# Reworked Strassen–Winograd scheduling of the MLP: raw scratch for the first up-projection pair, and a new product order with in-place weight combinations for the down projection

A Trainium2 kernel in Tile, reviewed for correctness before it was run.

## The reference

~~~python
import jax, jax.numpy as jnp
from jax import lax
import numpy as np
D_MODEL = 1024
BATCH = 1
SEQ = 1024
DEPTH = 1
DEC_BATCH = 8
DEC_SEQ = 1
PAST_LEN = 4096
PAGE_SIZE = 128
POOL_WINDOWS = (2, 4, 8, 16)
POOL_GROUPS = len(POOL_WINDOWS)
POOL_GROUP_WIDTH = 128
POOL_WIDTH = POOL_GROUPS * POOL_GROUP_WIDTH
POOL_BUF = max(POOL_WINDOWS) - 1
N_HEADS = 8
N_KV_HEADS = 2
HEAD_DIM = 64
GROUP = N_HEADS // N_KV_HEADS
Q_WIDTH = N_HEADS * HEAD_DIM
KV_WIDTH = N_KV_HEADS * HEAD_DIM
WINDOW = 128
BLOCK = WINDOW
D_FF = ((8 * D_MODEL + 3 * 256 - 1) // (3 * 256)) * 256
IN_WIDTH = POOL_WIDTH + Q_WIDTH + 2 * KV_WIDTH + 2 * D_MODEL
EPS = 1e-6
NEG = -1e30
kernel_name = "gated_pool_swa_hybrid_step"
def rms_norm(x, g):
    xf = x.astype(jnp.float32)
    y = xf * lax.rsqrt(jnp.mean(xf * xf, axis=-1, keepdims=True) + EPS)
    return (y * g.astype(jnp.float32)).astype(x.dtype)
def split_in(h, w_in, q_norm, k_norm):
    z = h @ w_in
    idx = np.cumsum([POOL_WIDTH, Q_WIDTH, KV_WIDTH, KV_WIDTH, D_MODEL]).tolist()
    u, q, k, v, ga, gb = jnp.split(z, idx, axis=-1)
    lead = z.shape[:-1]
    q = rms_norm(q.reshape(*lead, N_HEADS, HEAD_DIM), q_norm)
    k = rms_norm(k.reshape(*lead, N_KV_HEADS, HEAD_DIM), k_norm)
    v = v.reshape(*lead, N_KV_HEADS, HEAD_DIM)
    return u, q, k, v, ga, gb
def pool_mix(u_ext, pos, mix_w, scale):
    n, _, c = u_ext.shape
    t = pos.shape[0]
    uf = u_ext.astype(jnp.float32)
    cs = jnp.concatenate([jnp.zeros((n, 1, c), jnp.float32), jnp.cumsum(uf, axis=1)], axis=1)
    end = cs[:, POOL_BUF + 1:]
    u_new = uf[:, POOL_BUF:]
    outs = []
    for g, w in enumerate(POOL_WINDOWS):
        sl = slice(g * POOL_GROUP_WIDTH, (g + 1) * POOL_GROUP_WIDTH)
        start = cs[:, POOL_BUF + 1 - w: POOL_BUF + 1 - w + t, sl]
        cnt = jnp.minimum(pos + 1, w).astype(jnp.float32)[None, :, None]
        outs.append((end[..., sl] - start) / cnt - u_new[..., sl])
    y = jnp.stack(outs, axis=2).astype(u_ext.dtype)
    y = jnp.einsum("ntgc,gcd->ntgd", y, mix_w).reshape(n, t, POOL_WIDTH)
    return y * scale
def sink_attention(q, k, v, mask, sinks):
    n, tq = q.shape[:2]
    qg = q.reshape(n, tq, N_KV_HEADS, GROUP, HEAD_DIM)
    s = jnp.einsum("nqkgd,nskd->nkgqs", qg, k).astype(jnp.float32) * (HEAD_DIM ** -0.5)
    s = jnp.where(mask, s, NEG)
    sink = sinks.astype(jnp.float32).reshape(N_KV_HEADS, GROUP)[None, :, :, None, None]
    m = jnp.maximum(jnp.max(s, axis=-1, keepdims=True), sink)
    p = jnp.exp(s - m)
    denom = jnp.sum(p, axis=-1, keepdims=True) + jnp.exp(sink - m)
    o = jnp.einsum("nkgqs,nskd->nqkgd", (p / denom).astype(v.dtype), v)
    return o.reshape(n, tq, Q_WIDTH)
def merge_branches(y_pool, y_attn, ga, gb, w_pool_proj, w_attn_proj, w_out):
    merged = jax.nn.sigmoid(ga) * (y_pool @ w_pool_proj) + jax.nn.sigmoid(gb) * (y_attn @ w_attn_proj)
    return merged @ w_out
def swiglu(h, w_gate, w_up, w_down):
    return (jax.nn.silu(h @ w_gate) * (h @ w_up)) @ w_down
def prompt_layer(x, w_buf, norm1, w_in, q_norm, k_norm, sinks, pool_mix_w, pool_scale,
                 w_pool_proj, w_attn_proj, w_out, norm2, w_gate, w_up, w_down):
    b, s, _ = x.shape
    h = rms_norm(x, norm1)
    u, q, k, v, ga, gb = split_in(h, w_in, q_norm, k_norm)
    pos = jnp.arange(s)
    u_ext = jnp.concatenate([jnp.zeros((b, POOL_BUF, POOL_WIDTH), u.dtype), u], axis=1)
    y_pool = pool_mix(u_ext, pos, pool_mix_w, pool_scale)
    nb = s // BLOCK
    qb = q.reshape(b * nb, BLOCK, N_HEADS, HEAD_DIM)
    def band(a):
        ab = a.reshape(b, nb, BLOCK, N_KV_HEADS, HEAD_DIM)
        prev = jnp.concatenate([jnp.zeros_like(ab[:, :1]), ab[:, :-1]], axis=1)
        return jnp.concatenate([prev, ab], axis=2).reshape(b * nb, 2 * BLOCK, N_KV_HEADS, HEAD_DIM)
    kk, vv = band(k), band(v)
    blk = jnp.arange(nb)[:, None]
    qpos = blk * BLOCK + jnp.arange(BLOCK)[None, :]
    kpos = (blk - 1) * BLOCK + jnp.arange(2 * BLOCK)[None, :]
    d = qpos[:, :, None] - kpos[:, None, :]
    mask = (kpos[:, None, :] >= 0) & (d >= 0) & (d <= WINDOW)
    mask = jnp.broadcast_to(mask[None], (b, nb, BLOCK, 2 * BLOCK)).reshape(b * nb, 1, 1, BLOCK, 2 * BLOCK)
    y_attn = sink_attention(qb, kk, vv, mask, sinks).reshape(b, s, Q_WIDTH)
    x = x + merge_branches(y_pool, y_attn, ga, gb, w_pool_proj, w_attn_proj, w_out)
    x = x + swiglu(rms_norm(x, norm2), w_gate, w_up, w_down)
    return x, k[:, s - w_buf:], v[:, s - w_buf:], u[:, s - POOL_BUF:]
def sample_layer(x, cache_k, cache_v, state_pool, norm1, w_in, q_norm, k_norm, sinks, pool_mix_w,
                 pool_scale, w_pool_proj, w_attn_proj, w_out, norm2, w_gate, w_up, w_down):
    _, t, _ = x.shape
    w_buf = cache_k.shape[1]
    h = rms_norm(x, norm1)
    u, q, k, v, ga, gb = split_in(h, w_in, q_norm, k_norm)
    pos = PAST_LEN + jnp.arange(t)
    u_ext = jnp.concatenate([state_pool, u], axis=1)
    y_pool = pool_mix(u_ext, pos, pool_mix_w, pool_scale)
    kk = jnp.concatenate([cache_k, k], axis=1)
    vv = jnp.concatenate([cache_v, v], axis=1)
    kpos = jnp.concatenate([PAST_LEN - w_buf + jnp.arange(w_buf), pos])
    d = pos[:, None] - kpos[None, :]
    mask = ((d >= 0) & (d <= WINDOW))[None, None, None]
    y_attn = sink_attention(q, kk, vv, mask, sinks)
    x = x + merge_branches(y_pool, y_attn, ga, gb, w_pool_proj, w_attn_proj, w_out)
    x = x + swiglu(rms_norm(x, norm2), w_gate, w_up, w_down)
    return x, kk[:, -w_buf:], vv[:, -w_buf:], u_ext[:, -POOL_BUF:]
def setup_inputs(seed: int = 0) -> dict:
    key = jax.random.key(seed)
    ks = jax.random.split(key, 20)
    w_buf = min(WINDOW, PAST_LEN)
    f32 = jnp.float32
    def nrm(k, shape, scale):
        return jax.random.normal(k, shape, f32) * scale
    return {
        "x_prompt": nrm(ks[0], (BATCH, SEQ, D_MODEL), 1.0),
        "x_sample": nrm(ks[1], (DEC_BATCH, DEC_SEQ, D_MODEL), 1.0),
        "cache_k": nrm(ks[2], (DEPTH, DEC_BATCH, w_buf, N_KV_HEADS, HEAD_DIM), 1.0),
        "cache_v": nrm(ks[3], (DEPTH, DEC_BATCH, w_buf, N_KV_HEADS, HEAD_DIM), 1.0),
        "state_pool": nrm(ks[4], (DEPTH, DEC_BATCH, POOL_BUF, POOL_WIDTH), 1.0),
        "norm1": 1.0 + nrm(ks[5], (DEPTH, D_MODEL), 0.05),
        "w_in": nrm(ks[6], (DEPTH, D_MODEL, IN_WIDTH), D_MODEL ** -0.5),
        "q_norm": 1.0 + nrm(ks[7], (DEPTH, HEAD_DIM), 0.05),
        "k_norm": 1.0 + nrm(ks[8], (DEPTH, HEAD_DIM), 0.05),
        "sinks": nrm(ks[9], (DEPTH, N_HEADS), 0.5),
        "pool_mix_w": nrm(ks[10], (DEPTH, POOL_GROUPS, POOL_GROUP_WIDTH, POOL_GROUP_WIDTH), POOL_GROUP_WIDTH ** -0.5),
        "pool_scale": 1.0 + nrm(ks[11], (DEPTH, POOL_WIDTH), 0.1),
        "w_pool_proj": nrm(ks[12], (DEPTH, POOL_WIDTH, D_MODEL), POOL_WIDTH ** -0.5),
        "w_attn_proj": nrm(ks[13], (DEPTH, Q_WIDTH, D_MODEL), Q_WIDTH ** -0.5),
        "w_out": nrm(ks[14], (DEPTH, D_MODEL, D_MODEL), D_MODEL ** -0.5),
        "norm2": 1.0 + nrm(ks[15], (DEPTH, D_MODEL), 0.05),
        "w_gate": nrm(ks[16], (DEPTH, D_MODEL, D_FF), D_MODEL ** -0.5),
        "w_up": nrm(ks[17], (DEPTH, D_MODEL, D_FF), D_MODEL ** -0.5),
        "w_down": nrm(ks[18], (DEPTH, D_FF, D_MODEL), D_FF ** -0.5),
    }
def reference(x_prompt, x_sample, cache_k, cache_v, state_pool, norm1, w_in, q_norm, k_norm, sinks,
              pool_mix_w, pool_scale, w_pool_proj, w_attn_proj, w_out, norm2, w_gate, w_up, w_down):
    w_buf = cache_k.shape[2]
    xp, xs = x_prompt, x_sample
    kp, vp, pp, ksn, vsn, psn = [], [], [], [], [], []
    for l in range(DEPTH):
        shared = (norm1[l], w_in[l], q_norm[l], k_norm[l], sinks[l], pool_mix_w[l], pool_scale[l],
                  w_pool_proj[l], w_attn_proj[l], w_out[l], norm2[l], w_gate[l], w_up[l], w_down[l])
        xp, k_l, v_l, p_l = prompt_layer(xp, w_buf, *shared)
        xs, ks_l, vs_l, ps_l = sample_layer(xs, cache_k[l], cache_v[l], state_pool[l], *shared)
        kp.append(k_l); vp.append(v_l); pp.append(p_l)
        ksn.append(ks_l); vsn.append(vs_l); psn.append(ps_l)
    return (xp, xs, jnp.stack(kp), jnp.stack(vp), jnp.stack(pp), jnp.stack(ksn), jnp.stack(vsn), jnp.stack(psn))
_drawn_inputs = setup_inputs
def setup_inputs(seed=0):
    import zlib
    import numpy as np
    out = dict(_drawn_inputs(seed))
    spreads = {}
    factors = {'q_norm': 8.0, 'sinks': 31.828}
    for name, (base, spread) in spreads.items():
        noise = np.random.default_rng([zlib.crc32(name.encode()), seed]).standard_normal(out[name].shape)
        drawn = base * np.exp(spread * noise) if base else spread * noise
        out[name] = __import__('jax').numpy.asarray(drawn.astype(out[name].dtype))
    for name, factor in factors.items():
        out[name] = (out[name] * factor).astype(out[name].dtype)
    return out
~~~

## The kernel before

This version passed the check below.

Parts that the change does not touch are left out, as marked.

~~~python
from contextlib import ExitStack, contextmanager
import concourse.bass as bass
import concourse.tile as tile
from concourse import mybir
from concourse.masks import make_identity
F32 = mybir.dt.float32
F32R = mybir.dt.float32r
I32 = mybir.dt.int32
AF = mybir.ActivationFunctionType
ALU = mybir.AluOpType
AX = mybir.AxisListType
PSUM = bass.MemoryType.PSUM
DRAM = bass.MemoryType.DRAM
P = 128
NS = 8
SEQ = 1024
NT = NS + SEQ
KD = 8
D_FF = 2816
NF = D_FF // P
NEG = -1e30
EPS = 1e-6
CH = ((0, 264), (264, 384), (648, 384))
CB = ((0, 1), (2, 3, 4), (5, 6, 7))
_TC = dict(schedule_with_timeline_sim=True)
FILLS = (2, 2, 2) + (1,) * 12 + (2, 3, 7)
NFG = sum(FILLS) - 16
ORDER = (("g", 4), ("e", 0), ("g", 5), ("e", 1), ("g", 6), ("e", 2), ("b", 0), ("b", 1), ("e", 3), ("b", 2), ("b", 3),
         ("b", 4), ("b", 5), ("g", 7), ("b", 6), ("b", 7))
HALF = ((slice(0, 64), slice(64, 128)), (slice(64, 128), slice(0, 64)))
HT, NQ = NT // 2, NT // 4
def hybrid_step(tc, x_prompt, x_sample, cache_k, cache_v, state_pool, norm1, w_in, q_norm, k_norm, sinks,
# ... lines 33 to 36 left out
    V, A, G, T, SP = nc.vector, nc.scalar, nc.gpsimd, nc.tensor, nc.sync
    def pool(name, bufs=1, side="left", **kw):
        es = ExitStack()
        p = es.enter_context(tc.tile_pool(name=name, bufs=bufs, side=side, reuse_waits="tile", **kw))
        return p, es
    def psum_pool(name, bufs):
        es = ExitStack()
        p = es.enter_context(tc.tile_pool(name=name, bufs=bufs, space=PSUM, reuse_waits="tile"))
# ... lines 45 to 49 left out
    def t516(name):
        return tmp.tile([P, HT], F32, tag="t512", name=name)
    def t512(name):
        return t516(name)[:, :512]
    warm = const.tile([P, 1], F32, name="warm")
    V.memset(warm, 1.0)
    A.activation(warm, warm, AF.Square)
    ident = const.tile([P, P], F32, name="ident")
    make_identity(nc, ident)
    ones = const.tile([P, P], F32, name="ones")
    G.memset(ones, 1.0)
    bones = const.tile([P, P], F32, name="bones")
# ... lines 62 to 64 left out
    mask = const.tile([P, 384], F32, name="mask")
# ... lines 66 to 70 left out
    icnt = const.tile([P, 16], F32, name="icnt")
    for i in range(16):
        G.memset(icnt[:, i:i + 1], 1.0 / (i + 1))
    bm64 = const.tile([64, 8], F32, name="bm64")
# ... lines 75 to 79 left out
    sinkb = const.tile([P, 8], F32, name="sinkb")
    knb = const.tile([P, 64], F32, name="knb")
    sink64 = const.tile([64, 1], F32, name="sink64")
# ... lines 83 to 87 left out
    cols = const.tile([P, 22], F32, name="cols")
# ... lines 89 to 92 left out
    qn8 = const.tile([P, 1], F32, name="qn8")
    rq = const.tile([P, 8, 2, 4], F32, name="rq")
    ssq = const.tile([P, 8, 2, 4], F32, name="ssq")
    qks = const.tile([P, 5, NS], F32, name="qks")
    vst = const.tile([NS, P], F32, name="vst")
    def rsqrt(y, v, n, parts, e):
        a = const.tile([P, 40], F32, tag="rs_a", bufs=2, name="rs_a")[:parts, :n]
# ... lines 100 to 109 left out
    def rstd_of(ss, n, inv, name, parts=P, e=G):
        v = const.tile([P, 40], F32, tag="rs_v", bufs=2, name="rs_v")[:parts, :n]
        y = const.tile([P, 40], F32, tag="rs_y", bufs=3, name=name)[:parts, :n]
# ... lines 113 to 115 left out
    def wsplit(raw, nk, e=V, p=None, bufs=4):
        hi = (p or wp).tile([P, 4, P], F32R, tag="whi", bufs=bufs, name="whi")[:, :nk]
        lo = (p or wp).tile([P, 4, P], F32R, tag="wlo", bufs=bufs, name="wlo")[:, :nk]
# ... lines 119 to 121 left out
    def wraw(nk=4):
        return wp.tile([P, 4, P], F32, tag="wraw", bufs=3, name="wraw")[:, :nk]
    def wload(view, k0, k1, c0, e=V):
        us = []
        for k in range(k0, k1, 4):
# ... lines 127 to 147 left out
    def wsplit_q01(raws, j, e=V):
# ... lines 149 to 153 left out
        return [(hi[:, i], lo[:, i]) for i in range(8)]
    def wload_raw(view, c0):
        raw = unit(u1, "wr")[:, :1024].rearrange("p (k c) -> p k c", k=8)
        for k in (0, 4):
            SP.dma_start(raw[:, k:k + 4], view[:, k:k + 4, c0:c0 + P])
        return raw
    def wsplit2(raw, e=V):
        r = []
        for k in (0, 4):
# ... lines 163 to 171 left out
    def mm(ps, ws, rhs):
        n = len(ws)
        for k, (wh, wl) in enumerate(ws):
# ... lines 175 to 177 left out
            T.matmul(ps, lhsT=wl, rhs=xh, start=False, stop=(k == n - 1))
    def split(hi, lo, src, e=V):
        A.copy(hi, src)
        e.tensor_sub(lo, src, hi.bitcast(F32))
# ... lines 182 to 188 left out
    xscr = scr.tile([P, KD, NT], F32, name="xscr")
# ... lines 190 to 206 left out
    def unit(p, name, dt=F32):
        return p.tile([P, NT], dt, tag="u", name=name)
    ps1, ps1_es = psum_pool("ps1", 8)
    def bank(name):
        return ps1.tile([P, 512], F32, tag="ps", name=name)
    hTh = [unit(u1, f"hTh{k}", F32R) for k in range(KD)]
    hTl = [unit(u1, f"hTl{k}", F32R) for k in range(KD)]
    QA, QB = [], []
# ... lines 215 to 221 left out
    VV = kvp.tile([P, 8, 4, 64], F32R, name="VV")
# ... lines 223 to 240 left out
    def norm_load(c):
        tiles = []
        if c == 0:
            xt = st.tile([NS, 1024], F32, name="xs")
# ... lines 245 to 253 left out
    def norm_stats(c, tiles, on_act):
        nt = len(tiles)
        ss = const.tile([P, 4], F32, tag="ss", bufs=2, name="ss")
        if c == 0:
            V.memset(ss, 1.0)
        for i, (n, off, xt) in enumerate(tiles):
            junk = st.tile([P, 1024], F32, tag="junk", bufs=2, name="junk")
# ... lines 261 to 272 left out
    def turn(c, tiles, k):
# ... lines 274 to 280 left out
        def keep(e=A):
            xT = st.tile([P, 384], F32, tag="xT", bufs=8, name="xT")[:, :N]
# ... lines 283 to 310 left out
    def do_k(ws, c):
# ... lines 312 to 314 left out
        def rest():
# ... lines 316 to 319 left out
            def token_major():
# ... lines 321 to 325 left out
                ss = const.tile([P, 8], F32, tag="kss", bufs=2, name="kss")[:, :2 * nb]
# ... lines 327 to 351 left out
    def do_v(ws, c):
# ... lines 353 to 375 left out
        return rest
    def do_q(ws, c, j, bank, last=False):
        c0, N = CH[c]
        nb, o, b0 = len(CB[c]), (NS if c == 0 else 0), CB[c][0]
# ... lines 380 to 486 left out
    def ptile(tag, name):
        return ps2.tile([P, 512], F32, tag=tag, bufs=2, name=name)
# ... lines 489 to 491 left out
    def att_scores(b, kv):
# ... lines 493 to 497 left out
        a.pr = pr = at.tile([P, 4, 256], F32, tag="p", bufs=3, name="pr")
        mx = at.tile([P, 4], F32, tag="mx", bufs=3, name="mx")
        nm = at.tile([P, 4], F32, tag="nm", bufs=3, name="nm")
        dn = at.tile([P, 4], F32, tag="dn", bufs=3, name="dn")
        es = at.tile([P, 4], F32, tag="es", bufs=3, name="es")
        q_all = (QA, QB)[kv]
        kh = Kh[kv][:, k0:k0 + 256]
        kl = Kl[d, k0:k0 + 256]
        for jp in range(2):
            s = ptile("s", "s")
            for jj in range(2):
                j = 2 * jp + jj
                sv = s[:, 256 * jj:256 * jj + 256]
                T.matmul(sv, lhsT=q_all[j][:, q0:q0 + P], rhs=kh, start=True, stop=False)
                T.matmul(sv, lhsT=q_all[j][d, q0:q0 + P], rhs=kl, start=False, stop=True)
            for jj in range(2):
                j = 2 * jp + jj
                V.tensor_tensor_reduce(pr[:, j], s[:, 256 * jj:256 * jj + 256], mk, op0=ALU.add, op1=ALU.max,
                                       scale=rq[:, b, kv, j:j + 1], scalar=sinkb[:, 4 * kv + j:4 * kv + j + 1],
                                       accum_out=mx[:, j:j + 1])
        V.tensor_scalar(nm, mx, -1.0, None, op0=ALU.mult)
        V.tensor_sub(es, sinkb[:, 4 * kv:4 * kv + 4], mx)
        for j in range(4):
            A.activation(pr[:, j], pr[:, j], AF.Exp, bias=nm[:, j:j + 1], accum_out=dn[:, j:j + 1])
        A.activation(es, es, AF.Exp)
        V.tensor_add(dn, dn, es)
        V.reciprocal(dn, dn)
        for j in range(4):
            if j == 0:
                a.ins = G.tensor_scalar(pr[:, j], pr[:, j], dn[:, j:j + 1], None, op0=ALU.mult)
            elif j == 3:
                A.activation(pr[:, j], pr[:, j], AF.Copy, scale=dn[:, j:j + 1])
            else:
                V.tensor_scalar(pr[:, j], pr[:, j], dn[:, j:j + 1], None, op0=ALU.mult)
        return a
    def att_transpose(b, kv, a):
        a.ph, a.pl = {}, {}
        for hf in range(min(b + 1, 2)):
# ... lines 536 to 538 left out
            a.ph[hf] = at.tile([P, 512], F32R, tag="ph", bufs=3, name="ph")
            a.pl[hf] = at.tile([P, 512], F32R, tag="pl", bufs=3, name="pl")
            split(a.ph[hf], a.pl[hf], pt)
    yt = [None]
    def att_values(b, kv, a):
# ... lines 544 to 550 left out
        for hf in range(n):
            vv = VV[:, max(b - 1, 0) + hf, 2 * kv:2 * kv + 2].rearrange("p g d -> p (g d)")
            T.matmul(py, lhsT=vv, rhs=a.ph[hf], start=(hf == 0), stop=False)
            T.matmul(py, lhsT=vv, rhs=a.pl[hf], start=False, stop=(hf == n - 1))
        A.copy(y[d], py[e])
        V.tensor_add(y[d], py[d], y[d])
        if kv == 1:
            for j in range(4):
                a.ya = A.copy(QA[j][:, q0:q0 + P], y[:, P * j:P * j + P])
            for j in range(4):
                a.yv = V.tensor_sub(QB[j][:, q0:q0 + P], y[:, P * j:P * j + P], QA[j][:, q0:q0 + P].bitcast(F32))
    sums = const.tile([P, 4, 8], F32, name="sums")
# ... lines 563 to 579 left out
    def pool_means(g):
# ... lines 581 to 590 left out
        V.tensor_add(sums[:, g], sums[:, g], ug[:, 0:NS])
        src = ug[:, NS:NT]
        sw = [unit(u2 if g < 3 else u1, "sw")[:, :SEQ] for _ in range(min(2, g + 1))]
        for i in range(g + 1):
            d = 1 << i
            dst = sw[i % 2]
            V.tensor_add(dst[:, d:], src[:, d:], src[:, :SEQ - d])
            V.tensor_copy(dst[:, :d], src[:, :d])
            src = dst
        out = ug[:, NS:NT]
        hd = const.tile([P, 16], F32, tag="hd", bufs=2, name="hd")[:, :w]
        V.tensor_mul(hd, src[:, :w], icnt[:, :w])
        V.tensor_sub(hd, hd, out[:, :w])
        V.scalar_tensor_tensor(out, src, 1.0 / w, out, ALU.mult, ALU.subtract)
        V.tensor_copy(out[:, :w], hd)
        V.scalar_tensor_tensor(ug[:, 0:NS], sums[:, g], 1.0 / w, ug[:, 0:NS], ALU.mult, ALU.subtract)
        Eh.append(unit(u2 if g < 3 else u1, "Eh", F32R))
        El.append(unit(u2 if g < 3 else u1, "El", F32R))
        for c0, N in CH:
            split(Eh[g][:, c0:c0 + N], El[g][:, c0:c0 + N], ug[:, c0:c0 + N])
    def sample_attention():
        sm = at.tile([P, 40], F32, tag="sm", bufs=1, name="sqs")
        A.activation(sm, qks.rearrange("p j b -> p (j b)"), AF.Square)
        pss = ptile("t", "pss")
        T.matmul(pss[:, :40], lhsT=bones, rhs=sm, start=True, stop=True)
        r = rstd_of(pss[:, :40], 40, 1.0 / 64, "rstds")
        V.tensor_mul(qks.rearrange("p j b -> p (j b)"), qks.rearrange("p j b -> p (j b)"), r)
# ... lines 618 to 654 left out
        mx = at.tile([64, 4], F32, tag="smx", bufs=1, name="smx")
# ... lines 656 to 663 left out
        z = at.tile([64, 8], F32, tag="sz", bufs=1, name="sz")
# ... lines 665 to 679 left out
        pY = ptile("t", "pY")
        T.matmul(pY[:, 0:64], lhsT=vst, rhs=zT, start=True, stop=False)
        for b in range(8):
            T.matmul(pY[:, 8 * b:8 * b + 8], lhsT=cvs[b // 4][:, b % 4], rhs=pT[:, 8 * b:8 * b + 8],
                     start=False, stop=(b == 7))
        yv = pY[:, 0:64].rearrange("p (b h) -> p h b", h=8)
        for kv in range(2):
            d = slice(64 * kv, 64 * kv + 64)
            for j in range(4):
                A.copy(QA[j][d, 0:NS], yv[d, 4 * kv + j])
        for kv in range(2):
            d = slice(64 * kv, 64 * kv + 64)
            for j in range(4):
                V.tensor_sub(QB[j][d, 0:NS], yv[d, 4 * kv + j], QA[j][d, 0:NS].bitcast(F32))
    if True:
        wqs[3] = wload_q(3)
        bank_q[0] = bq = lambda name: ptile("mm" if name == "pq" else "t", name)
        do_q(wqs[3], 0, 3, bq, True)()
        def q_fill(j, c, load, last=False):
            if load:
                wqs[j] = wload_q(j)
            do_q(wqs[j], c, j, bq, last)()
        fill = [lambda a=a: q_fill(*a) for a in ((3, 1, False), (2, 1, False, True),
                                                 (2, 2, False), (3, 2, True, True))]
        fill += [lambda g=g, c=c: u_group(g, c) for g in range(4) for c in range(3)]
        wg = [None]
        def gate_fill(m, c):
            if c == 0:
                wg[0] = wload(win_v, 0, 8, 2304 + P * m)
                if m > 1:
                    tm.append(unit(kp, f"t{m}"))
            ps = group(wg[0], hTh, hTl, c, ptile("mm", "pg0"))
            V.tensor_mul(tm[m][:, CH[c][0]:CH[c][0] + CH[c][1]], ps, bc_of(c))
            tick()
        fill += [lambda m=m, c=c: gate_fill(m, c) for m in range(8) for c in range(3)][:NFG]
        flush()
        pool_state()
        sample = sample_attention()
        units = [(b, kv) for b in range(8) for kv in range(2)]
        live = {}
        for i, nf in enumerate(FILLS):
            if i < 16:
                live[i] = att_scores(*units[i])
            for _ in range(nf):
                fill.pop(0)()
            if not nf:
                tick()
            if 0 <= i - 1 < 16:
# ... lines 728 to 737 left out
    kvp_es.close()
    u2, u2_es = pool("u2", bufs=7, side="right")
    ps3, ps3_es = psum_pool("ps3", 8)
    def bank3(name):
        return ps3.tile([P, 512], F32, tag="p2" if name == "po" else "ps", bufs=2 if name == "po" else 6, name=name)
    with tc.issue_after(live[15].ins.ins):
        shift_caches()
    Eh, El = [], []
    raw = wraw()
    SP.dma_start(raw, pool_mix_w[0].rearrange("g c d -> c g d"))
    mh, ml = wsplit(raw, 4)
    def mix(g):
        for c in range(3):
            c0, N = CH[c]
            ps = bank3("pm")[:, :N]
            mm(ps, [(mh[:, g], ml[:, g])], lambda k: (Eh[g][:, c0:c0 + N], El[g][:, c0:c0 + N]))
            A.activation(Eh[g][:, c0:c0 + N], ps, AF.Copy, scale=psc[g])
            V.scalar_tensor_tensor(El[g][:, c0:c0 + N], ps, psc[g], Eh[g][:, c0:c0 + N].bitcast(F32),
# ... lines 756 to 768 left out
    def attn_gate(m):
        if m == len(tm):
            tm.append(unit(kp if m < 5 else u2 if m < 6 else u1, f"t{m}"))
        gate(2304, m, tm[m], wg[0] if m * 3 < NFG else None, max(NFG - m * 3, 0))
    def attn_proj(m):
        ws = wload_attn(P * m)
        for c in range(3):
            c0, N = CH[c]
            ps = group(ws, QA, QB, c, bank3("pa"))
            V.tensor_mul(tm[m][:, c0:c0 + N], ps, tm[m][:, c0:c0 + N])
            tick()
    for what, m in ORDER:
        if what == "e":
            with tc.issue_after(live[15].yv.ins):
                pool_means(m)
        elif what == "g":
            attn_gate(m)
        elif what == "b":
            attn_proj(m)
    wscr = [scr.tile([P, 2, 4, P], F32, name=f"w{i}") for i in range(14)]
    def first_pair():
        for o, view in ((0, wg_v), (7, wu_v)):
            def load(kh, m):
                w = wraw()
                SP.dma_start(w, view[:, 4 * kh:4 * kh + 4, P * m:P * m + P])
                return w
            def keep(i, w):
                for a, part in enumerate(wsplit(w, 4)):
                    SP.dma_start(wscr[o + i][:, a], part.bitcast(F32))
            w = load(0, 0)
            keep(0, w)
            yield
            b12 = load(0, 1)
            V.tensor_sub(w, b12, w)
            keep(4, w)
            yield
            b22 = load(1, 1)
            keep(6, b22)
            yield
            V.tensor_sub(b12, b22, b12)
            keep(3, b12)
            yield
            V.tensor_sub(w, b22, w)
            keep(1, w)
            yield
            b21 = load(1, 0)
            keep(2, b21)
            yield
            V.tensor_sub(w, b21, w)
            keep(5, w)
            yield
    pre = first_pair()
    sg = []
    for m in range(8):
        sg.append(unit(u1, f"sg{m}"))
        gate(1280, m, sg[m])
        for _ in range(2):
# ... lines 826 to 829 left out
    for m in range(8):
        ws = wload(wpp_v, 0, 4, P * m)
        Mh.append(unit(u1, "mh", F32R))
        Ml.append(unit(u1, "ml", F32R))
        for c in range(3):
            c0, N = CH[c]
# ... lines 836 to 844 left out
    def dbank(name):
        return pd.tile([P, 2, 512], F32, tag="d", name=name)
    x2scr = scr.tile([P, KD, 2, 2, NQ], F32, name="x2scr")
    sscr = [[scr.tile([P, 2, 2, NQ], F32, name=f"s{i}_{kp}") for kp in range(6)] for i in range(7)]
    mw, mw_es = pool("mw", side="right")
    xb, xb_es = pool("xb", side="right")
    xa, xa_es = pool("xa", side="right")
    def quarter(t, s):
        return slice(HT * t + NQ * s, HT * t + NQ * s + NQ)
    XG, acc = [], []
    for s, p in enumerate((xa, xb)):
        XG.append(p.tile([P, 2, KD, NQ], F32, name=f"xg{s}"))
        acc.append(p.tile([P, 2, NQ], F32, name=f"acc{s}"))
    def wide(name):
        return mw.tile([P, 1024], F32, tag="raw", bufs=4, name=name)
    def out_proj(s, m):
# ... lines 861 to 863 left out
        SP.dma_start(x2, xs)
        ps = dbank("pw")
        for t in range(2):
            mm(ps[:, t, :NQ], ws, lambda k: (Mh[k][:, quarter(t, s)], Ml[k][:, quarter(t, s)]))
        V.tensor_add(x2, ps[:, :, :NQ], x2)
        SP.dma_start(x2scr[:, m, :, s], x2)
        if m == 0:
# ... lines 871 to 880 left out
    NG = 86
    def norm_scale(s):
        pst = dbank("pst")
        parts = [x.rearrange("p t c -> p (t c)") for x in (acc[s], last[s])]
        for i in range(6):
            for n, a in enumerate(parts):
                T.matmul(pst[:NG, 0, 2 * i:2 * i + 2], lhsT=a[:, NG * i:NG * i + NG], rhs=ones[:, 0:2],
                         start=(n == 0), stop=(n == 1))
# ... lines 889 to 892 left out
        yield
        pb = dbank("pb3")
        for t in range(2):
            T.matmul(pb[:, t, :NQ], lhsT=ones[:NG], rhs=dg[:, 3 * t:3 * t + 3].rearrange("p i c -> p (i c)"),
                     start=True, stop=True)
        for kh, t in ((0, 0), (1, 0), (0, 1), (1, 1)):
            x = XG[s][:, t, 4 * kh:4 * kh + 4]
            V.tensor_mul(x, x, pb[:, t, :NQ].unsqueeze(1).broadcast_to([P, 4, NQ]))
        yield
    def combos(s, out):
        B = lambda t, kh: XG[s][:, t, 4 * kh:4 * kh + 4].rearrange("p k c -> p (k c)")
        a11, a12, a21, a22 = B(0, 0), B(0, 1), B(1, 0), B(1, 1)
        def parts(i, src):
            hi, lo = unit(u1, f"c{i}h", F32R), unit(u1, f"c{i}l", F32R)
            split(hi, lo, src)
            out[i] = [x.rearrange("p (k c) -> p k c", k=4) for x in (hi, lo)]
        s1, s2 = unit(u1, "s1"), unit(u1, "s2")
        V.tensor_add(s1, a21, a22)
        parts(1, a11)
        yield
        V.tensor_sub(s2, s1, a11)
        parts(2, a12)
        yield
# ... lines 916 to 920 left out
        yield
        parts(5, s1)
        yield
        parts(4, a22)
        yield
        parts(3, a12)
        yield
    def chain(*gens):
        for g in gens:
            yield from g
    hc = [{}, {}]
    for m in range(8):
        out_proj(0, m)
    norm = chain(norm_scale(0), combos(0, hc[0]))
    for m in range(8):
        out_proj(1, m)
        for _ in range((1, 0, 1, 1, 2, 2, 1, 1)[m]):
            next(norm)
    xa_es.close()
    m0, m0_es = pool("m0", bufs=10, side="right")
    mt = [m0]
    def half(name):
        return mt[0].tile([P, 2, NQ], F32, tag="h", name=name)
    nth = [0]
    def wparts(src):
        if nth[0] is None:
            return wsplit(src, 4)
        nth[0] += 1
        return wsplit(src, 4) if nth[0] % 5 else wsplit(src, 4, p=mw, bufs=1)
    def wtemp(name):
        return wp.tile([P, 4, P], F32, tag="wraw", bufs=3, name=name)
    def wblocks(view, c0):
        r = []
        for kh in range(2):
            raw = wide("raw").rearrange("p (k m c) -> p k m c", k=4, m=2)
            SP.dma_start(raw.rearrange("p k m c -> p k (m c)"), view[:, 4 * kh:4 * kh + 4, c0:c0 + 2 * P])
            r += [raw[:, :, 0], raw[:, :, 1]]
        b11, b12, b21, b22 = r
        t1, t2, t3 = (wtemp(x) for x in ("t1", "t2", "t3"))
        V.tensor_sub(t1, b12, b11)
        V.tensor_sub(t2, b22, t1)
        yield wparts(b11)
        yield wparts(t2)
        yield wparts(b21)
        V.tensor_sub(t3, b22, b12)
        yield wparts(t3)
        yield wparts(t1)
        V.tensor_sub(t2, b21, t2)
        yield wparts(t2)
        yield wparts(b22)
    def triple(ps, wh, wl, ah, al, start, stop):
        T.matmul(ps, lhsT=wh, rhs=ah, start=start, stop=False, skip_group_check=True)
        T.matmul(ps, lhsT=wh, rhs=al, start=False, stop=False, skip_group_check=True)
        T.matmul(ps, lhsT=wl, rhs=ah, start=False, stop=stop, skip_group_check=True)
    def strassen(ws, streams, out):
        sl = slice(streams[0], streams[-1] + 1)
        def bank(name):
            return dbank(name)[:, sl, :NQ]
        def prod(i, ps, start, stop):
            wh, wl = next(ws)
            for n, s in enumerate(streams):
                ah, al = hc[s][i]
                for k in range(4):
                    triple(ps[:, n], wh[:, k], wl[:, k], ah[:, k], al[:, k], start and k == 0, stop and k == 3)
        x = bank("px")
        prod(1, x, True, True)
        s1, t16, t167 = out.temps()
        s1, t16, t167 = s1[:, sl], t16[:, sl], t167[:, sl]
        A.copy(s1, x)
        yield
        y = bank("py")
        prod(6, y, True, True)
        V.tensor_add(t16, y, s1)
        yield
        prod(2, x, False, True)
        out.block(0, 0, x, None, sl)
        yield
        prod(7, y, False, True)
        V.tensor_add(t167, y, s1)
        yield
        z = bank("pz")
        prod(5, z, True, True)
        out.block(1, 1, z, t167, sl)
        yield
        prod(4, y, False, True)
        out.block(1, 0, y, s1, sl)
        yield
        prod(3, z, False, True)
        out.block(0, 1, z, t16, sl)
        yield
    class Gate:
        def __init__(self):
            self.g11 = half("g11")
            self.t = None
        def temps(self):
            if self.t is None:
                self.t = [half(x) for x in ("g21", "g12", "g22")]
                self.g = {(0, 0): self.g11, (1, 0): self.t[0], (0, 1): self.t[1], (1, 1): self.t[2]}
            return self.t
        def block(self, t, m, ps, add, sl):
            g = self.g[t, m][:, sl]
            if add is None:
                A.activation(g, ps, AF.Silu)
            else:
                V.tensor_add(g, ps, add)
                A.activation(g, g, AF.Silu)
    class Up:
        def __init__(self, gate):
            self.gate = gate
        def temps(self):
            return [half(x) for x in ("us1", "ut16", "ut167")]
        def block(self, t, m, ps, add, sl):
            g = self.gate.g[t, m][:, sl]
            if add is None:
                V.tensor_mul(g, ps, g)
            else:
                V.tensor_add(add, ps, add)
                V.tensor_mul(g, add, g)
    def save(p, g, sl):
        def put(i, a):
            SP.dma_start(sscr[i - 1][p // 2][:, p % 2, sl], a[:, sl])
        def comb(op, o, a, b):
            op(o[:, sl], a[:, sl], b[:, sl])
        a11, a12, a21, a22 = g[0, 0], g[0, 1], g[1, 0], g[1, 1]
        put(1, a11)
        s1, s2, s4 = half("fs1"), half("fs2"), half("fs4")
        comb(V.tensor_add, s1, a21, a22)
        put(4, a22)
        put(5, s1)
        comb(V.tensor_sub, s2, s1, a11)
        put(6, s2)
        comb(V.tensor_sub, a21, a11, a21)
        put(7, a21)
        put(2, a12)
        comb(V.tensor_sub, s4, a12, s2)
        put(3, s4)
    norm = chain(norm_scale(1), combos(1, hc[1]))
    def kept(o, in_units):
        for i in range(7):
            if in_units:
                u = unit(u1, "wk", F32R)
                SP.dma_start(u[:, :1024].bitcast(F32), wscr[o + i].rearrange("p a k c -> p (a k c)"))
                u = u[:, :1024].rearrange("p (a k c) -> p a k c", a=2, k=4)
                yield u[:, 0], u[:, 1]
            else:
                r = [wp.tile([P, 4, P], F32R, tag=t, bufs=4, name=t) for t in ("whi", "wlo")]
                for a in range(2):
                    SP.dma_start(r[a].bitcast(F32), wscr[o + i][:, a])
                yield r
    for n, (p, streams) in enumerate([(0, [0])] + [(p, [0, 1]) for p in range(1, 11)] + [(0, [1])]):
        g = Gate()
        u_ = Up(g)
        for i, _ in enumerate(chain(strassen(wblocks(wg_v, 2 * P * p) if p else kept(0, n), streams, g),
                                    strassen(wblocks(wu_v, 2 * P * p) if p else kept(7, n), streams, u_))):
            if n == 0 and i in (1, 4, 5, 6, 7, 8, 9, 10, 11):
                next(norm)
        if n == 0:
            for _ in norm:
                pass
        save(p, g.g, slice(streams[0], streams[-1] + 1))
        if n == 1:
            m0_es.close()
            xb_es.close()
            m1, m1_es = pool("m1", bufs=16, side="right")
            mt[0] = m1
    KPS = (1, 2, 3, 4, 5, 0)
    KKS = [kk for kp in KPS for kk in (2 * kp, 2 * kp + 1) if kk < 11]
    TAIL = KKS[-3:]
    def srcs(i, r):
        for kp in KPS:
            n = 2 if kp < 5 else 1
            raw = unit(u1, "ar")
            SP.dma_start(raw[:, :HT * n], sscr[i - 1][kp][:, :n].rearrange("p k s c -> p (k s c)"))
            hi, lo = unit(u1, "ah", F32R), unit(u1, "al", F32R)
            split(hi[:, :HT * n], lo[:, :HT * n], raw[:, :HT * n])
            for k in range(n):
                r[2 * kp + k] = [x[:, HT * k:HT * k + HT].rearrange("p (s c) -> p s c", s=2) for x in (hi, lo)]
            yield
    def wd_row(f, m, dst):
        SP.dma_start(dst.rearrange("p j c -> p (j c)"), wd_v[:, f, 512 * m:512 * m + 512])
        return dst
    def dtemp(name):
        return Y["w"].tile([P, 4, P], F32, tag="wd", bufs=4, name=name)
    H1, H2 = {}, {}
    def keep(h, kk):
        if kk % 2 == 0:
            u = unit(u1, "H")[:, :1024].rearrange("p (k j c) -> p k j c", k=2, j=4)
            h[kk], h[kk + 1], h["pair", kk] = u[:, 0], u[:, 1], u
        return h[kk]
    def operand(i, kk):
        k0, k1 = 2 * kk, 2 * kk + 1
        if i == 1:
            return wd_row(k0, 0, keep(H1, kk))
        if i == 2:
            return wd_row(k1, 0, dtemp("d21"))
        if i == 6:
            w = wd_row(k0, 1, dtemp("d12"))
            h2 = wd_row(k1, 1, keep(H2, kk))
            V.tensor_sub(h2, h2, w)
            V.tensor_add(H1[kk], H1[kk], h2)
            return H1[kk]
        if i == 7:
            return H2[kk]
        if i == 4:
            w = wd_row(k1, 0, dtemp("d21"))
            V.tensor_sub(w, w, H1[kk])
            return w
        if i == 5:
            w = dtemp("t1")
            wd_row(k1, 1, H2[kk])
            V.tensor_sub(w, H2[kk], H1[kk])
            return w
    def down(i, ps, start, stop, mid=None):
        r = {}
        a = srcs(i, r)
        def one(j, kk, w):
            for s in range(2):
                triple(ps[j][:, s, :NQ], w[0][:, j], w[1][:, j], r[kk][0][:, s], r[kk][1][:, s],
                       start and kk == KKS[0], stop and kk == KKS[-1])
        tail = {}
        for kk in KKS:
            if kk not in r:
                next(a)
            w = wparts(operand(i, kk))
            if kk in TAIL:
                tail[kk] = w
            else:
                for j in range(4):
                    one(j, kk, w)
            if mid and kk == KKS[5]:
                mid()
        for j in range(4):
            for kk in TAIL:
                one(j, kk, tail[kk])
    def residual(t, m):
        r = []
        for j in range(4):
            y = half(f"y{t}{m}")
            SP.dma_start(y, x2scr[:, 4 * m + j, t])
            r.append(y)
        return r
    def store(f, t, y):
        y = y.rearrange("p s c -> p (s c)")
        po = dbank("po")
        small, n = (slice(0, NS), NS) if t == 0 else (slice(0, 4), 4)
        cs = [NS, NS + P, NS + 2 * P, HT - P] if t == 0 else [4 + P * b for b in range(4)]
        for b, c in enumerate(cs):
            T.transpose(po[:, 0, P * b:P * b + P], y[:, c:c + P], ident)
        T.transpose(po[:n, 1, 0:P], y[:, small], ident)
        ob, o2 = t512("ob3"), t512("ys")
        A.copy(ob, po[:, 0])
        V.tensor_copy(o2[:n, :P], po[:n, 1, 0:P])
        cols_ = slice(P * f, P * f + P)
        if t == 0:
            SP.dma_start(y_sample[:, 0, cols_], o2[:NS, :P])
            SP.dma_start(y_prompt[0, 0:3 * P, cols_].rearrange("(b p) c -> p b c", p=P),
                         ob[:, :3 * P].rearrange("p (b c) -> p b c", c=P))
            SP.dma_start(y_prompt[0, 3 * P:508, cols_], ob[4:, 3 * P:])
        else:
            SP.dma_start(y_prompt[0, 508:512, cols_], o2[:4, :P])
            SP.dma_start(y_prompt[0, 512:1024, cols_].rearrange("(b p) c -> p b c", p=P),
                         ob.rearrange("p (b c) -> p b c", c=P))
    J = range(4)
    Y = {}
    x = [dbank("dx") for _ in J]
    def residuals():
        m1_es.close()
        mw_es.close()
        md, es = pool("md", bufs=18, side="right")
        mt[0] = md
        Y["w"] = md
        for t, m in ((0, 1), (1, 1), (1, 0), (0, 0)):
            Y[t, m] = residual(t, m)
        Y["es"] = es
    nth[0] = None
    down(1, x, True, True, residuals)
    y12, y22, y21, y11 = Y[0, 1], Y[1, 1], Y[1, 0], Y[0, 0]
    for j in J:
        s1 = half("ds1")
        A.copy(s1, x[j][:, :, :NQ])
        for y in (y12, y22, y21):
            G.tensor_add(y[j], y[j], s1)
    down(2, x, False, True)
    for j in J:
        V.tensor_add(y11[j], x[j][:, :, :NQ], y11[j])
    y = [dbank("dy") for _ in J]
    down(6, y, True, True)
    for j in J:
        V.tensor_add(y12[j], y[j][:, :, :NQ], y12[j])
    down(7, y, False, True)
    for j in J:
        V.tensor_add(y22[j], y[j][:, :, :NQ], y22[j])
    down(4, y, False, True)
    for j in J:
        V.tensor_add(y21[j], y[j][:, :, :NQ], y21[j])
    z = [dbank("dz") for _ in J]
    down(5, z, True, True)
    for j in J:
        V.tensor_add(y22[j], z[j][:, :, :NQ], y22[j])
    a = {}
    for _ in srcs(3, a):
        pass
    def full(j):
        return [(4 * m + j, t, yy[j]) for t, m, yy in ((0, 0, y11), (1, 0, y21), (1, 1, y22))]
    def part(j):
        return [(4 + j, 0, y12[j])]
    todo = full(0) + full(1) + part(0) + full(2) + part(1) + full(3) + part(2)
    for j in J:
        for kg in range(3):
            n = min(4, 11 - 4 * kg)
            wh, wl = (wp.tile([P, 4, P], F32R, tag=t, bufs=4, name=t) for t in ("whi", "wlo"))
            for q in range(0, n, 2):
                k = min(2, n - q)
                kk = 4 * kg + q
                src = H2["pair", kk][:, :k, j]
                split(wh[:, q:q + k], wl[:, q:q + k], src)
            for k in range(n):
                kk = 4 * kg + k
                ah, al = a[kk]
                for s in range(2):
                    triple(z[j][:, s, :NQ], wh[:, k], wl[:, k], ah[:, s], al[:, s], False, kk == 10)
                if j and kk % 2:
                    store(*todo.pop(0))
        V.tensor_add(y12[j], z[j][:, :, :NQ], y12[j])
    store(*part(3)[0])
    flush()
    for e in (Y["es"], pd_es, u1_es, scr_es, tmp_es, wp_es, const_es):
        e.close()
_INS = ["x_prompt", "x_sample", "cache_k", "cache_v", "state_pool", "norm1", "w_in", "q_norm", "k_norm", "sinks",
        "pool_mix_w", "pool_scale", "w_pool_proj", "w_attn_proj", "w_out", "norm2", "w_gate", "w_up", "w_down"]
_OUTS = [(1, 1024, 1024), (8, 1, 1024), (1, 1, 128, 2, 64), (1, 1, 128, 2, 64), (1, 1, 15, 512),
         (1, 8, 128, 2, 64), (1, 8, 128, 2, 64), (1, 8, 15, 512)]
def kernel(**inputs):
    import numpy as _np
    import concourse.bacc as _bacc
    from concourse.bass_utils import run_bass_kernel_spmd as _run
    nc = _bacc.Bacc("TRN2", target_bir_lowering=False, num_devices=1)
    arrays, args = {}, []
    for name in _INS:
        a = _np.ascontiguousarray(inputs[name])
        arrays[f"in_{name}_dram"] = a
        args.append(nc.dram_tensor(f"in_{name}_dram", a.shape, mybir.dt.from_np(a.dtype), kind="ExternalInput").ap())
    for i, shape in enumerate(_OUTS):
        args.append(nc.dram_tensor(f"out_{i}_dram", shape, F32, kind="ExternalOutput").ap())
    with tile.TileContext(nc, schedule_with_timeline_sim=True) as tc:
        hybrid_step(tc, *args)
    r = _run(nc, [arrays], core_ids=[0])
    return tuple(r.results[0][f"out_{i}_dram"] for i in range(len(_OUTS)))
~~~

## The change

The change cuts scratch traffic for the first up-projection pair and reorders the down projection among the three Strassen–Winograd products of the MLP. For the first gate/up pair, only the gate keeps presplit halves in DRAM; the up side keeps its four combined blocks in raw F32, rereads the three plain blocks from the weights and splits them on use. The down projection now runs its products in the order 1, 2, 5, 3, 6, 7, 4, so that `H1` and `H2` turn in place into each next operand, with `ahead` preparing some of them one product early. Residual blocks are loaded as they are needed, and the last product finishes the lower-left block while the other outputs are stored.

~~~diff
--- before.py
+++ after.py
@@ -784,18 +784,22 @@
         elif what == "g":
             attn_gate(m)
         elif what == "b":
             attn_proj(m)
-    wscr = [scr.tile([P, 2, 4, P], F32, name=f"w{i}") for i in range(14)]
+    wscr = [scr.tile([P, 2, 4, P], F32, name=f"w{i}") for i in range(7)]
+    tscr = {i: scr.tile([P, 4, P], F32, name=f"t{i}") for i in (1, 3, 4, 5)}
     def first_pair():
-        for o, view in ((0, wg_v), (7, wu_v)):
+        for up, view in enumerate((wg_v, wu_v)):
             def load(kh, m):
                 w = wraw()
                 SP.dma_start(w, view[:, 4 * kh:4 * kh + 4, P * m:P * m + P])
                 return w
             def keep(i, w):
-                for a, part in enumerate(wsplit(w, 4)):
-                    SP.dma_start(wscr[o + i][:, a], part.bitcast(F32))
+                if not up:
+                    for a, part in enumerate(wsplit(w, 4)):
+                        SP.dma_start(wscr[i][:, a], part.bitcast(F32))
+                elif i in tscr:
+                    SP.dma_start(tscr[i], w)
             w = load(0, 0)
             keep(0, w)
             yield
             b12 = load(0, 1)
@@ -1054,25 +1058,30 @@
         put(2, a12)
         comb(V.tensor_sub, s4, a12, s2)
         put(3, s4)
     norm = chain(norm_scale(1), combos(1, hc[1]))
-    def kept(o, in_units):
+    def kept_gate(early):
         for i in range(7):
-            if in_units:
+            if i < early:
+                r = [wp.tile([P, 4, P], F32R, tag=t, bufs=4, name=t) for t in ("whi", "wlo")]
+                for a in range(2):
+                    SP.dma_start(r[a].bitcast(F32), wscr[i][:, a])
+                yield r
+            else:
                 u = unit(u1, "wk", F32R)
-                SP.dma_start(u[:, :1024].bitcast(F32), wscr[o + i].rearrange("p a k c -> p (a k c)"))
+                SP.dma_start(u[:, :1024].bitcast(F32), wscr[i].rearrange("p a k c -> p (a k c)"))
                 u = u[:, :1024].rearrange("p (a k c) -> p a k c", a=2, k=4)
                 yield u[:, 0], u[:, 1]
-            else:
-                r = [wp.tile([P, 4, P], F32R, tag=t, bufs=4, name=t) for t in ("whi", "wlo")]
-                for a in range(2):
-                    SP.dma_start(r[a].bitcast(F32), wscr[o + i][:, a])
-                yield r
+    def kept_up():
+        for i, (kh, m) in enumerate(((0, 0), (0, 0), (1, 0), (0, 0), (0, 0), (0, 0), (1, 1))):
+            raw = unit(u1, "wk")[:, :512].rearrange("p (k c) -> p k c", k=4) if i < 3 else wtemp("wk")
+            SP.dma_start(raw, tscr[i] if i in tscr else wu_v[:, 4 * kh:4 * kh + 4, P * m:P * m + P])
+            yield wparts(raw)
     for n, (p, streams) in enumerate([(0, [0])] + [(p, [0, 1]) for p in range(1, 11)] + [(0, [1])]):
         g = Gate()
         u_ = Up(g)
-        for i, _ in enumerate(chain(strassen(wblocks(wg_v, 2 * P * p) if p else kept(0, n), streams, g),
-                                    strassen(wblocks(wu_v, 2 * P * p) if p else kept(7, n), streams, u_))):
+        for i, _ in enumerate(chain(strassen(wblocks(wg_v, 2 * P * p) if p else kept_gate(0 if n else 5), streams, g),
+                                    strassen(wblocks(wu_v, 2 * P * p) if p else kept_up(), streams, u_))):
             if n == 0 and i in (1, 4, 5, 6, 7, 8, 9, 10, 11):
                 next(norm)
         if n == 0:
             for _ in norm:
@@ -1108,29 +1117,31 @@
             h[kk], h[kk + 1], h["pair", kk] = u[:, 0], u[:, 1], u
         return h[kk]
     def operand(i, kk):
         k0, k1 = 2 * kk, 2 * kk + 1
+        h1 = keep(H1, kk) if i == 1 else H1[kk]
         if i == 1:
-            return wd_row(k0, 0, keep(H1, kk))
+            return wd_row(k0, 0, h1)
         if i == 2:
             return wd_row(k1, 0, dtemp("d21"))
+        if i == 5:
+            w = wd_row(k0, 1, dtemp("d12"))
+            V.tensor_sub(h1, w, h1)
+            return h1
+        if i == 3:
+            return wd_row(k1, 1, keep(H2, kk))
         if i == 6:
-            w = wd_row(k0, 1, dtemp("d12"))
-            h2 = wd_row(k1, 1, keep(H2, kk))
-            V.tensor_sub(h2, h2, w)
-            V.tensor_add(H1[kk], H1[kk], h2)
-            return H1[kk]
+            V.tensor_sub(h1, H2[kk], h1)
+            return h1
         if i == 7:
             return H2[kk]
-        if i == 4:
-            w = wd_row(k1, 0, dtemp("d21"))
-            V.tensor_sub(w, w, H1[kk])
-            return w
-        if i == 5:
-            w = dtemp("t1")
-            wd_row(k1, 1, H2[kk])
-            V.tensor_sub(w, H2[kk], H1[kk])
-            return w
+    def ahead(i, kk):
+        if i == 6:
+            w = wd_row(2 * kk, 0, dtemp("d11"))
+            V.tensor_sub(H2[kk], H1[kk], w)
+        elif i == 7:
+            w = wd_row(2 * kk + 1, 0, dtemp("d21"))
+            V.tensor_sub(H1[kk], w, H1[kk])
     def down(i, ps, start, stop, mid=None):
         r = {}
         a = srcs(i, r)
         def one(j, kk, w):
@@ -1141,8 +1152,9 @@
         for kk in KKS:
             if kk not in r:
                 next(a)
             w = wparts(operand(i, kk))
+            ahead(i, kk)
             if kk in TAIL:
                 tail[kk] = w
             else:
                 for j in range(4):
@@ -1181,68 +1193,63 @@
             SP.dma_start(y_prompt[0, 512:1024, cols_].rearrange("(b p) c -> p b c", p=P),
                          ob.rearrange("p (b c) -> p b c", c=P))
     J = range(4)
     Y = {}
-    x = [dbank("dx") for _ in J]
-    def residuals():
+    def open_d():
         m1_es.close()
         mw_es.close()
-        md, es = pool("md", bufs=18, side="right")
-        mt[0] = md
-        Y["w"] = md
-        for t, m in ((0, 1), (1, 1), (1, 0), (0, 0)):
-            Y[t, m] = residual(t, m)
-        Y["es"] = es
+        md, Y["es"] = pool("md", bufs=20, side="right")
+        mt[0] = Y["w"] = md
+    def add(out, ps, b):
+        for j in J:
+            V.tensor_add(out[j], ps[j][:, :, :NQ], b[j])
+    def block(t, m):
+        Y[t, m] = residual(t, m)
+        for j in J:
+            V.tensor_add(Y[t, m][j], Y[t, m][j], s1[j])
     nth[0] = None
-    down(1, x, True, True, residuals)
-    y12, y22, y21, y11 = Y[0, 1], Y[1, 1], Y[1, 0], Y[0, 0]
+    x = [dbank("dx") for _ in J]
+    down(1, x, True, True, open_d)
+    s1 = [half("ds1") for _ in J]
     for j in J:
-        s1 = half("ds1")
-        A.copy(s1, x[j][:, :, :NQ])
-        for y in (y12, y22, y21):
-            G.tensor_add(y[j], y[j], s1)
-    down(2, x, False, True)
-    for j in J:
-        V.tensor_add(y11[j], x[j][:, :, :NQ], y11[j])
+        A.copy(s1[j], x[j][:, :, :NQ])
+    Y[0, 0] = residual(0, 0)
+    down(2, x, False, True, lambda: block(1, 1))
+    add(Y[0, 0], x, Y[0, 0])
+    z = [dbank("dz") for _ in J]
+    down(5, z, True, True, lambda: block(0, 1))
+    add(Y[1, 1], z, Y[1, 1])
+    down(3, z, False, True)
+    add(Y[0, 1], z, Y[0, 1])
     y = [dbank("dy") for _ in J]
-    down(6, y, True, True)
-    for j in J:
-        V.tensor_add(y12[j], y[j][:, :, :NQ], y12[j])
+    down(6, y, True, True, lambda: block(1, 0))
+    add(Y[0, 1], y, Y[0, 1])
     down(7, y, False, True)
-    for j in J:
-        V.tensor_add(y22[j], y[j][:, :, :NQ], y22[j])
-    down(4, y, False, True)
-    for j in J:
-        V.tensor_add(y21[j], y[j][:, :, :NQ], y21[j])
-    z = [dbank("dz") for _ in J]
-    down(5, z, True, True)
-    for j in J:
-        V.tensor_add(y22[j], z[j][:, :, :NQ], y22[j])
+    add(Y[1, 1], y, Y[1, 1])
     a = {}
-    for _ in srcs(3, a):
+    for _ in srcs(4, a):
         pass
-    def full(j):
-        return [(4 * m + j, t, yy[j]) for t, m, yy in ((0, 0, y11), (1, 0, y21), (1, 1, y22))]
+    def done(j):
+        return [(4 * m + j, t, Y[t, m][j]) for t, m in ((0, 0), (0, 1), (1, 1))]
     def part(j):
-        return [(4 + j, 0, y12[j])]
-    todo = full(0) + full(1) + part(0) + full(2) + part(1) + full(3) + part(2)
+        return [(j, 1, Y[1, 0][j])]
+    todo = done(0) + done(1) + part(0) + done(2) + part(1) + done(3) + part(2)
     for j in J:
         for kg in range(3):
             n = min(4, 11 - 4 * kg)
             wh, wl = (wp.tile([P, 4, P], F32R, tag=t, bufs=4, name=t) for t in ("whi", "wlo"))
             for q in range(0, n, 2):
                 k = min(2, n - q)
-                kk = 4 * kg + q
-                src = H2["pair", kk][:, :k, j]
+                src = H1["pair", 4 * kg + q][:, :k, j]
                 split(wh[:, q:q + k], wl[:, q:q + k], src)
             for k in range(n):
                 kk = 4 * kg + k
                 ah, al = a[kk]
                 for s in range(2):
-                    triple(z[j][:, s, :NQ], wh[:, k], wl[:, k], ah[:, s], al[:, s], False, kk == 10)
+                    triple(y[j][:, s, :NQ], wh[:, k], wl[:, k], ah[:, s], al[:, s], False, kk == 10)
                 if j and kk % 2:
                     store(*todo.pop(0))
-        V.tensor_add(y12[j], z[j][:, :, :NQ], y12[j])
+        V.tensor_add(Y[1, 0][j], y[j][:, :, :NQ], Y[1, 0][j])
     store(*part(3)[0])
     flush()
     for e in (Y["es"], pd_es, u1_es, scr_es, tmp_es, wp_es, const_es):
         e.close()
~~~

## The check

The check is the build for the chip, then a run in the instruction-level simulator with its race detector on. The run must end, and the outputs must be finite and agree with the reference within bounds. The ways it can end:

A. it passes
B. a data race: two accesses to the same memory (SBUF, PSUM or DRAM) that nothing orders, a PSUM bank conflict among them
C. a semaphore race: a wait that different increments can meet, or an increment or clear that is not ordered with a wait and can change what the wait sees
D. deadlock or hang: instructions wait on each other for ever, whether the build finds the cycle, the simulator stops, or the run times out
E. NaN or inf turns up in an output or on the way
F. wrong values: finite, but they differ from the reference by more than the check allows
G. a read of memory that was never written or still holds another tile's data, or an access out of bounds
H. the build refuses the kernel: no space, an operand or instruction that the hardware rules do not allow, or a check of the builder such as low-precision accumulation
I. the chip stops the program with an error

## The review, before the run

**Down-projection algebra (most at stake).** `save` still stores a11, a12, S4, a22, S1, S2, S3 under indices 1 to 7. The weight operands, product by product:
- i=1: `H1` = B11.
- i=2: `d21` = B21.
- i=5: `V.tensor_sub(h1, w, h1)` gives T1 = B12−B11.
- i=3: `H2` = B22.
- i=6: `V.tensor_sub(h1, H2[kk], h1)` gives T2 = B22−T1. `ahead` then sets `H2` = T2−B11 = B22−B12 = T3.
- i=7: the operand is T3. `ahead` then sets `H1` = B21−T2, the sign-flipped T4 that the old code also used.
- i=4: the last loop reads `H1["pair", ...]`.

`ahead` runs after `wparts(operand(i, kk))` and never writes the operand just split. Tile orders the write after read on the shared unit.

**Output sums.**
- Y[0,0] takes P1+P2.
- Y[1,1] takes P1, then P5 before P3 joins `z`, then P6+P7.
- Y[0,1] takes P1, P5+P3 and P6.
- Y[1,0] takes P1 and P6+P7+P4.

All four match Winograd. Each `block` call precedes the first `add` into its block: (1,1) in down 2, (0,1) in down 5, (1,0) in down 6.

**PSUM.** x, z and y are groups of four two-bank tiles used one group after another, as before. `start` is set only at `KKS[0]` of products 1, 5 and 6, and the two `s` halves lie in separate banks. Reads between accumulations (`A.copy`, `add`) are tracked against the next matmul. `store` needs a bank only from j=1, after `y[0]` has been drained.

**Store list.** `todo` holds 12+3 = 15 entries. Pops are 5 odd kk for each of j=1..3, also 15. `part(0)` is pop 6 (j=2); `part(1)` and `part(2)` are pops 10 and 14 (j=3). Each comes after its final add. `part(3)` follows the loop.

**`md` slots and space.** Tag `h` holds 4 `s1` + 16 Y tiles = 20, equal to `bufs=20`. Size is 20×2080 + 4×2048 = 49,792 bytes per partition, each 2064-byte `h` slot padded to a multiple of 32. The closed `m1` (33,280) and `mw` (16,384 + 4,096) free 53,760. `dtemp` is first used in product 2, after `open_d` ran in product 1.

**First pair.** Product order by index is 1, 6, 2, 7, 5, 4, 3. `tscr` keys 1, 3, 4, 5 hold T2, T3, T1, T4. Indices 0, 2, 6 reread (0,0), (1,0), (1,1), which are B11, B21, B22. The yields of `first_pair` are unchanged. `SP.dma_start(tscr[i], w)` reads `w` before the next in-place subtract, and Tile tracks that. Shapes are `[P, 4, P]` on both sides.

**Slots in `u1` (least trusted, because its `bufs` is not shown).** During n=0, 14 units of `hc[0]` stay live while `hc[1]` grows to 14, so the old code already needed 28. The new `wk` units appear at steps 5 to 9. They are freed by a matmul or split that depends only on `hc[0]`, never on later `hc[1]` parts. At step 9, before `parts(5)`, `hc[0]`, the four finished pairs and `s1` are 23 units, or 24 if `s2` is still live. A shortage therefore costs waiting, not a cycle. At n=11 `hc[0]` is dead. In the down phase H1+H2 take 12, the A parts 12 and `ar` one, the same peak as before.

**`wp` and `mw`.** `wtemp("wk")` shares the three `wraw` slots and is freed after its split. The shifted `nth` count only changes which split goes to `mw`, which is still open. TAIL holds three of four `whi`/`wlo` slots, as before.

**Uninitialised reads.** Pair 10 is read as `[:, :1, j]`, so the unwritten half for kk=11 is never touched. Units are read only over the 512 or 1024 columns loaded.

**Numerics.** T3 as T2−B11 adds two F32 roundings to the one of B22−B12, each about 1e-7 relative. The hi/lo split is unchanged.

**Names and engines.** `s1` is bound before any `block` lambda runs. Moving adds from GpSimd to Vector leaves at most one PSUM input per instruction.

Chances: A 91%, B 1%, C 0.5%, D 3%, E 0.5%, F 2%, G 0.5%, H 1%, I 0.5%.

Forecast: A

## The result

The version passed the check. It also gave the right result on a Trainium2 chip.

## An earlier try

An earlier version of this change deadlocked:

~~~text
DeadlockException: Deadlock detected!
Tile raw_7611 (needed by I-7612, InstDMACopy from kernel.py::960) is waiting for a slot of tag 'raw' (without tag= or offset=, a tile's tag is its name) of pool 'mw' (bufs=4); all of that tag's slots are held by raw_7145, raw_7147, raw_7368, raw_7370.
Tile t1_7372 (needed by I-7375, InstTensorTensor from kernel.py::964) is waiting for a slot of tag 'wraw' of pool 'wp' (bufs=3); all of that tag's slots are held by t1_7149, t2_7150, t3_7151.
Tile wk_7089 (needed by I-7090, InstDMACopy from kernel.py::1077) is waiting for a slot of tag 'u' of pool 'u1' (bufs=28); all of that tag's slots are held by c1h_6484, c1h_6940, c1l_6485, c1l_6941, c2h_6558, c2h_6961, c2l_6559, c2l_6962, c3h_6786, c3h_7085, c3l_6787, c3l_7086, c4h_6714, c4h_7060, c4l_6715, c4l_7061, c5h_6641, c5h_7037, c5l_6642, c5l_7038, c6h_6563, c6h_6989, c6l_6564, c6l_6990, c7h_6637, c7h_7014, c7l_6638, c7l_7015.
Tile whi_7377 (needed by I-7379, InstTensorCopy from kernel.py::119) is waiting for a slot of tag 'whi' (without tag= or offset=, a tile's tag is its name) of pool 'mw' (bufs=1); all of that tag's slots are held by whi_7216.
[cut]
~~~

From that version to this one:

~~~diff
--- before.py
+++ after.py
@@ -1067,25 +1067,25 @@
                     SP.dma_start(r[a].bitcast(F32), wscr[i][:, a])
                 yield r
             else:
                 u = unit(u1, "wk", F32R)
                 SP.dma_start(u[:, :1024].bitcast(F32), wscr[i].rearrange("p a k c -> p (a k c)"))
                 u = u[:, :1024].rearrange("p (a k c) -> p a k c", a=2, k=4)
                 yield u[:, 0], u[:, 1]
     def kept_up():
         for i, (kh, m) in enumerate(((0, 0), (0, 0), (1, 0), (0, 0), (0, 0), (0, 0), (1, 1))):
-            raw = unit(u1, "wk")[:, :512].rearrange("p (k c) -> p k c", k=4)
+            raw = unit(u1, "wk")[:, :512].rearrange("p (k c) -> p k c", k=4) if i < 3 else wtemp("wk")
             SP.dma_start(raw, tscr[i] if i in tscr else wu_v[:, 4 * kh:4 * kh + 4, P * m:P * m + P])
             yield wparts(raw)
     for n, (p, streams) in enumerate([(0, [0])] + [(p, [0, 1]) for p in range(1, 11)] + [(0, [1])]):
         g = Gate()
         u_ = Up(g)
-        for i, _ in enumerate(chain(strassen(wblocks(wg_v, 2 * P * p) if p else kept_gate(0 if n else 4), streams, g),
+        for i, _ in enumerate(chain(strassen(wblocks(wg_v, 2 * P * p) if p else kept_gate(0 if n else 5), streams, g),
                                     strassen(wblocks(wu_v, 2 * P * p) if p else kept_up(), streams, u_))):
             if n == 0 and i in (1, 4, 5, 6, 7, 8, 9, 10, 11):
                 next(norm)
         if n == 0:
             for _ in norm:
                 pass
         save(p, g.g, slice(streams[0], streams[-1] + 1))
         if n == 1:
             m0_es.close()
~~~

## Why

**Slots of `u1`.** The earlier try decides this point. Its deadlock report gives `u1` as `bufs=28`, with every slot held by `c1h_…` to `c7l_…`, two sets of fourteen. The older set is `hc[0]`; the newer set, `c1h_6940` to `c3l_7086`, is `hc[1]`.

The waiter is `wk_7089`, numbered after all 28 holders. Line 1077 of that version is the `SP.dma_start(raw, …)` in `kept_up`.

Which block it was can be counted:
- Nine `next(norm)` calls run at steps 1, 4, 5, 6, 7, 8, 9, 10 and 11. The first two belong to `norm_scale`; the other seven each make one pair.
- The `hc[0]` tile numbers confirm two plus seven. With the pattern `(1, 0, 1, 1, 2, 2, 1, 1)`, the pairs 2, 6 and 7, 5 are created close together (6558/6563 and 6637/6641), and the rest are spread out.
- Pair 3 of `hc[1]` therefore appears at step 11, and `wk_7089` is asked for at step 12. That is the sixth up block, i=5.

From then on all 28 slots stay taken. `(p, [0, 1]) for p in range(1, 11)` reads `hc[0]` and `hc[1]` through p=10, and no `hc[0]` unit is released before that. Those later products stand behind the waiter. The split of `wk_7089` is the sixth `wparts` call, so it goes to `whi`/`wlo` of `wp`. Tiles of one tag are first written in code order, so the next pair's `wp` splits cannot pass it. The waiter needs an `hc[0]` unit whose last read is in p=10, and p=10 needs the waiter.

This version has `if i < 3 else wtemp("wk")`. The last up block in `u1` comes at step 9. By then `hc[0]` holds 14 units and pairs 1, 2, 6 and 7 hold 8; with `s1` and `s2` that makes 24 of 28, beside whichever short-lived `wk` units are still held. Blocks 3 to 6 use the three `wraw` slots, which are freed by the split in `wparts(raw)`. At n=11 `hc[0]` has no reader left, and 14 + 7 + 3 units fit.

**In-place operands.** `ahead(i, kk)` follows `w = wparts(operand(i, kk))`. At i=6 it overwrites `H2`, which is not the operand just split. At i=7 it overwrites `H1` after `H2` was split. It gives B22−B12 for product 7 and B21−T2 for product 4. Running `ahead` for i=6 before `operand` would form it from an `H1` that is not yet T2 and give wrong values; not run.

**Sums.** `add(Y[1, 1], z, Y[1, 1])` precedes `down(3, z, False, True)`, so product 3 reaches only `Y[0, 1]`. `add(Y[1, 1], y, …)` follows product 7 and precedes product 4. Moving either add past the next product would add a foreign product; not run.

**Residual slots.** `bufs=20` covers four `s1` and sixteen Y tiles, so `block(1, 0)` needs no release.

**Stores.** There are 15 entries and 15 pops. `part(0)` is the seventh, in the j=2 trip, after its add. Each PSUM tile fills two of eight banks, so the four `y` tiles fill PSUM. `if j and kk % 2` keeps every store behind the draining of `y[0]`.

**Not settled.** Two edits were made together. The printed part of the report names no tile of `kept_gate`, so whether it needed 5 instead of 4 is open. In the earlier try up blocks 3 and 4 did get a slot in `u1`, since the tile that waits is the sixth block's; a version that moves only blocks 5 and 6 to `wraw` was not run.

## On a chip

A simulator pass does not by itself show the state of real PSUM; the Trainium skill's PSUM page says a matmul without `first_mm` adds only where the written bits are set, and that a synchronised read in mid-group is allowed, which the partial reads of `y` and `z` rely on. Here the chip run also gave the right result, so for this version nothing of that kind showed. Speed is not shown.

## The review in hindsight

The forecast was right, and its least trusted place, the slots of `u1`, is exactly where the earlier try deadlocked. The deciding step was "The new `wk` units appear at steps 5 to 9" together with "23 units, or 24 if `s2` is still live", set against the 28 that the old code already needed. The report confirms `bufs=28`.

One thing left unsaid belongs to the line "A shortage therefore costs waiting, not a cycle". It holds for these five steps, but the review did not say where it stops holding. Two more steps along, pairs 5, 4 and 3 complete `hc[1]`, the pool is full until p=10, and a unit asked for then closes a cycle if the products up to p=10 stand behind it. Naming step 12 as the edge would have shown why the last up blocks go to `wtemp("wk")`, and that the change stops two blocks short of the edge.

## What to carry to other kernels

When a change moves short-lived tiles into a pool that also holds long-lived ones, count the pool at each step of the interleaving, not only at its start and end. Find the step from which the long-lived tiles fill every slot, and the trip that last reads them. For a request before that step, check what frees the slot it may wait for, and that this does not stand behind the request; a request after it, if those last readers stand behind it, is a deadlock, as the earlier try was.
